# A change to a kernel

A Trainium2 kernel in Tile for eight cores. Each change is traced through the code before it is run; then its result is given, and at the end why.

## The inputs

From the reference program:

~~~python
D_MODEL = 1024
BATCH = 1
SEQ = 512
DEPTH = 1
HEAD_DIM = 64
MIX_WIDTH = D_MODEL
DIFF_VDIM = 2 * HEAD_DIM
DIFF_HEADS = (MIX_WIDTH // 2) // DIFF_VDIM
SB_HEADS = (MIX_WIDTH // 2) // HEAD_DIM
DIFF_QK = DIFF_HEADS * 2 * HEAD_DIM
DIFF_V = DIFF_HEADS * DIFF_VDIM
SB_W = SB_HEADS * HEAD_DIM
IN_COLS = 2 * DIFF_QK + DIFF_V + 3 * SB_W
Q_BLOCK = 128
N_GROUPS = 4
EXPERTS_PER_GROUP = 8
TOP_K_IN_GROUP = 2
D_EXPERT = 256
N_MOD = 6
EPS = 1e-6
kernel_name = "hymba_diff_stickbreak_hmoe_block"
_drawn_inputs = setup_float32
def setup_float32(seed: int = 0) -> dict:
    key = jax.random.key(0)
    ks = jax.random.split(key, 24)
    f32 = jnp.float32
    L, D, d = DEPTH, D_MODEL, HEAD_DIM
    G, E, F = N_GROUPS, EXPERTS_PER_GROUP, D_EXPERT
    nrm = lambda k, shape, s: jax.random.normal(k, shape, f32) * s
    return {
        "x": nrm(ks[0], (BATCH, SEQ, D), 1.0),
        "c": nrm(ks[1], (BATCH, D), 1.0),
        "w_ada": nrm(ks[2], (L, D, N_MOD * D), 0.5 * D ** -0.5),
        "b_ada": nrm(ks[3], (L, N_MOD * D), 0.02),
        "g_attn": 1.0 + nrm(ks[4], (L, D), 0.05),
        "w_in": nrm(ks[5], (L, D, IN_COLS), D ** -0.5),
        "q_norm_g": 1.0 + nrm(ks[6], (L, d), 0.05),
        "k_norm_g": 1.0 + nrm(ks[7], (L, d), 0.05),
        "lambda_q1": nrm(ks[8], (L, d), 0.1),
        "lambda_k1": nrm(ks[9], (L, d), 0.1),
        "lambda_q2": nrm(ks[10], (L, d), 0.1),
        "lambda_k2": nrm(ks[11], (L, d), 0.1),
        "diff_out_g": 1.0 + nrm(ks[12], (L, DIFF_VDIM), 0.05),
        "sb_out_g": 1.0 + nrm(ks[13], (L, d), 0.05),
        "w_out": nrm(ks[14], (L, MIX_WIDTH, D), MIX_WIDTH ** -0.5),
        "g_ffn": 1.0 + nrm(ks[15], (L, D), 0.05),
        "w_group": nrm(ks[16], (L, D, G), D ** -0.5),
        "b_group": nrm(ks[17], (L, G), 0.01),
        "w_erouter": nrm(ks[18], (L, G, D, E), D ** -0.5),
        "b_expert": nrm(ks[19], (L, G, E), 0.01),
        "w1": nrm(ks[20], (L, G, E, D, F), D ** -0.5),
        "w3": nrm(ks[21], (L, G, E, D, F), D ** -0.5),
        "w2": nrm(ks[22], (L, G, E, F, D), F ** -0.5),
    }
def setup_float32(seed=0):
    import zlib
    import numpy as np
    out = dict(_drawn_inputs(seed))
    spreads = {}
    factors = {'g_attn': 3.439,
     'q_norm_g': 6.832,
     'k_norm_g': 7.317,
     'lambda_q1': 4.368,
     'lambda_k1': 8.0,
     'lambda_q2': 8.0,
     'diff_out_g': 5.338,
     'sb_out_g': 4.548,
     'g_ffn': 3.164,
     'b_group': 8.0,
     'b_expert': 8.0}
    for name, (base, spread) in spreads.items():
        noise = np.random.default_rng([zlib.crc32(name.encode()), seed]).standard_normal(out[name].shape)
        drawn = base * np.exp(spread * noise) if base else spread * noise
        out[name] = __import__('jax').numpy.asarray(drawn.astype(out[name].dtype))
    for name, factor in factors.items():
        out[name] = (out[name] * factor).astype(out[name].dtype)
    return out
def setup_inputs():
    return {k: jnp.asarray(v).astype(jnp.bfloat16) for k, v in setup_float32(0).items()}
~~~

## The kernel

This version passes the check below.

~~~python
import numpy as np
import ml_dtypes
import concourse.bass as bass
from concourse import mybir
BF = mybir.dt.bfloat16
F32 = mybir.dt.float32
F32R = mybir.dt.float32r
AF = mybir.ActivationFunctionType
ALU = mybir.AluOpType
AX = mybir.AxisListType
GROUPS = [list(range(8))]
NEG = -1.0e30
EPS = 1e-6
CAP = 64
SYNC_DEP = mybir.DependencyInfo(mybir.DependencyClass.Sync, mybir.DependencyReason.DATA)
def input_shard_spec():
    e = (None, ("core_a", "core_b"), "hbm", None, None)
    return {"w1": e, "w3": e, "w2": e}
def _alibi():
    s = np.arange(512)
    t = np.zeros((8, 2, 512))
    for r in range(8):
        slope = 2.0 ** (-2.0 * (r // 2 + 1))
        t[r, 0] = slope * 128 * (s // 128)
        t[r, 1] = slope * (s % 128)
    return t.astype(ml_dtypes.bfloat16)
def kernel(tc, ins, outs):
    nc = tc.nc
    V, S, G, T, SP = nc.vector, nc.scalar, nc.gpsimd, nc.tensor, nc.sync
    pid = nc.partition_id()
    alibi_d = nc.inline_tensor(_alibi(), name="alibi_tab")
    with tc.sbuf_pool(name="sb", bufs=1) as P, tc.psum_pool(name="ps", bufs=7) as PP, tc.psum_pool(name="pw", bufs=1) as PW:
        pools = [P]
        def sb(name, shape, dt=F32):
            return pools[-1].tile(shape, dt, name=name)
        def keep(name, shape, dt=F32):
            return P.tile(shape, dt, name=name)
        def bank(name, dt=F32, n=512):
            return PP.tile([128, n], dt, name=name, tag="bank")
        warm_ps = PW.tile([128, 512], F32, name="warm_ps")
        def keep_warm(n):
            for _ in range(n):
                T.matmul(warm_ps[:], zerob[:, 0:128], warm_rhs[:], start=True, stop=True)
        def after(inst, earlier, why):
            tc.add_manual_dep(inst.ins, earlier.ins.name, SYNC_DEP, reason=why)
        def exchange(out_ap, in_ap, stream=None, **how):
            red = "reduce" in how
            with tc.collective(replica_groups=GROUPS, shared_ins=[in_ap] if red else [], shared_outs=[out_ap], sems=1, stream=stream) as cc:
                (recv,) = cc.sems
                inc = cc.remote_dma_broadcast_einops(out_ap, in_ap, remote_sem=recv, **how)
                cc.wait_inc(recv, inc, acquire=[out_ap], acquire_for_writing=[in_ap] if red else [])
        phase_a = tc.sbuf_pool(name="pa", bufs=1)
        pools.append(phase_a.__enter__())
        cin = keep("cin", [8, 128], BF)
        SP.dma_start(out=cin[:], in_=ins["c"].rearrange("o (k p) -> (o k) p", p=128))
        wada = ins["w_ada"][0]
        wada1 = sb("wada1", [128, 8, 256], BF)
        S.dma_start(out=wada1[:], in_=wada.rearrange("(k p) (j c) -> p k j c", p=128, c=256)[:, :, bass.ds(pid, 1), :].rearrange("p k o c -> p k (o c)"))
        rows = keep("rows", [96, 128], BF)
        V.memset(rows[:], 0.0)
        S.dma_start(out=rows[8:16, :], in_=ins["g_attn"].rearrange("o (k p) -> (o k) p", p=128))
        S.dma_start(out=rows[24:72, :], in_=ins["b_ada"].rearrange("o (k p) -> (o k) p", p=128))
        x = sb("x", [128, 4, 1024], BF)
        xsrc = ins["x"][0].rearrange("(b p) d -> p b d", p=128)
        SP.dma_start(out=x[:, 0:2, :], in_=xsrc[:, 0:2, :])
        SP.dma_start(out=x[:, 2:4, :], in_=xsrc[:, 2:4, :])
        SP.dma_start(out=rows[72:73, 0:64], in_=ins["q_norm_g"][:, :])
        SP.dma_start(out=rows[73:74, 0:64], in_=ins["k_norm_g"][:, :])
        W = sb("W", [128, 8, 448], BF)
        w64 = ins["w_in"][0].rearrange("(k p) (j c) -> p k j c", p=128, c=64)
        w128 = ins["w_in"][0].rearrange("(k p) (j c) -> p k j c", p=128, c=128)
        head = pid // 2
        def colchunk(view, idx):
            return view[:, :, bass.ds(idx, 1), :].rearrange("p k o c -> p k (o c)")
        wload = []
        for i, (c0, c1, view, idx) in enumerate((
            (0, 64, w64, pid + 8), (64, 128, w64, pid + 32), (128, 192, w64, pid), (192, 256, w64, pid + 24),
            (256, 384, w128, head + 8), (384, 448, w64, pid + 40),
        )):
            wload.append(SP.dma_start(out=W[:, :, c0:c1], in_=colchunk(view, idx)))
        onesf = keep("onesf", [128, 128])
        V.memset(onesf[:], 1.0)
        ones = keep("ones", [128, 128], BF)
        V.memset(ones[:], 1.0)
        ones_neg = keep("ones_neg", [128, 128], BF)
        V.memset(ones_neg[:], -1.0)
        zerob = keep("zerob", [128, 128], BF)
        V.memset(zerob[:], 0.0)
        warm_rhs = keep("warm_rhs", [128, 512], BF)
        V.memset(warm_rhs[:], 0.0)
        onesr = keep("onesr", [128, 2], F32R)
        V.tensor_copy(onesr[:], onesf[:, 0:2])
        mhalf = keep("mhalf", [128, 4])
        V.memset(mhalf[:], -0.5)
        epst = keep("epst", [128, 1])
        V.memset(epst[:], EPS)
        colscale = keep("colscale", [128, 1])
        V.memset(colscale[:], 1.0)
        V.memset(colscale[64:128, :], 0.125)
        rows2 = keep("rows2", [16, 128], BF)
        V.memset(rows2[:], 0.0)
        gvec = keep("gvec", [128, 1])
        V.memset(gvec[:], 1.0)
        dummy = keep("dummy", [1, 8])
        behind = []
        def made(name, src, fill, op, base, cm, step, dt=BF):
            t = keep(name, [128, 128], dt)
            inst = G.affine_select(out=t[:], in_=src[:], pattern=[[step, 128]], compare_op=op, fill=fill, base=base, channel_multiplier=cm)
            if behind:
                after(inst, behind[0], "GpSimd is free for the exchange")
            return t
        ident = made("ident", ones, 0.0, ALU.is_equal, 0, 1, -1)
        identf = made("identf", onesf, 0.0, ALU.is_equal, 0, 1, -1, F32)
        ordered = tc.manual_schedule(engines={mybir.EngineType.PE, mybir.EngineType.Activation, mybir.EngineType.DVE})
        ordered.__enter__()
        S.activation(dummy[:, 0:1], epst[0:1, :], AF.Silu)
        keep_warm(4)
        cT_ps = bank("cvec_ps", BF)
        T.transpose(cT_ps[:, 0:8], cin[:], ident[0:8, 0:8])
        sc_f = sb("sc_f", [128, 8])
        S.activation(sc_f[:], cT_ps[:, 0:8], AF.Silu)
        cs = sb("cs", [128, 8, 2], BF)
        V.tensor_copy(cs[:, :, 0], sc_f[:])
        V.tensor_tensor(cs[:, :, 1], sc_f[:], cs[:, :, 0], ALU.subtract)
        def ada(w, m_count, name):
            ps = bank(name + "_ps")
            for m in range(m_count):
                for k in range(8):
                    T.matmul(ps[:, 2 * m:2 * m + 2], w[:, k, m * 128:(m + 1) * 128], cs[:, k, :], start=(k == 0), stop=(k == 7))
            mine = sb(name + "_mine", [128, m_count])
            last = V.tensor_reduce(mine[:], ps[:, 0:2 * m_count].rearrange("p (m t) -> p m t", t=2), axis=AX.X, op=ALU.add)
            return mine, last
        keep_warm(4)
        m1, m1_inst = ada(wada1, 2, "ada1")
        keep_warm(2)
        mod1 = sb("mod1", [128, 8, 2])
        exchange(mod1[:], m1[:], repeat="R p f -> S p R f")
        for d in wload[2:]:
            after(d, m1_inst, "keep the queue short for the exchange")
        behind.append(m1_inst)
        mask_k = made("mask_k", zerob, NEG, ALU.is_gt, 0, -1, 1)
        tri_neg = made("tri_neg", ones_neg, 0.0, ALU.is_ge, 0, 1, -1)
        mask_q = made("mask_q", zerob, NEG, ALU.is_ge, 0, 1, -1)
        tri_lt = made("tri_lt", ones, 0.0, ALU.is_gt, 0, -1, 1)
        hsel = keep("hsel", [128, 2, 4, 16])
        behind_hsel = G.affine_select(out=hsel[:], in_=onesf[:].rearrange("p (a j q) -> p a j q", a=2, j=4), pattern=[[-16, 2], [-32, 4], [-1, 16]], compare_op=ALU.is_equal, fill=0.0, base=0, channel_multiplier=1)
        after(behind_hsel, m1_inst, "GpSimd is free for the exchange")
        psel = keep("psel", [128, 8, 16], BF)
        behind_psel = G.affine_select(out=psel[:], in_=ones[:].rearrange("p (r q) -> p r q", q=16), pattern=[[-16, 8], [-1, 16]], compare_op=ALU.is_equal, fill=0.0, base=0, channel_multiplier=1)
        after(behind_psel, m1_inst, "GpSimd is free for the exchange")
        psum16 = keep("psum16", [128, 16])
        V.tensor_reduce(psum16[:], psel[:].rearrange("p r q -> p q r"), axis=AX.X, op=ALU.add)
        rsum = keep("rsum", [128, 4, 64], BF)
        V.memset(rsum[:], 0.0)
        for b in range(4):
            G.tensor_copy(rsum[:, b, b * 16:(b + 1) * 16], psum16[:])
        iota1 = keep("iota1", [128, CAP], BF)
        G.iota(iota1[:], [[1, CAP]], base=1, channel_multiplier=0, allow_small_or_imprecise_dtypes=True)
        sel8f = keep("sel8f", [8, 8, 128])
        behind_sel8f = G.affine_select(out=sel8f[:], in_=onesf[0:8, 0:1].unsqueeze(2).to_broadcast([8, 8, 128]), pattern=[[-1, 8], [0, 128]], compare_op=ALU.is_equal, fill=0.0, base=0, channel_multiplier=1)
        after(behind_sel8f, m1_inst, "GpSimd is free for the exchange")
        wada2 = sb("wada2", [128, 8, 512], BF)
        SP.dma_start(out=wada2[:], in_=wada.rearrange("(k p) (j c) -> p k j c", p=128, c=512)[:, :, bass.ds(pid + 4, 1), :].rearrange("p k o c -> p k (o c)"))
        late = []
        al = keep("al", [2, 512], BF)
        late.append(SP.dma_start(out=al[:], in_=alibi_d[bass.ds(pid, 1), :, :].rearrange("o a s -> (o a) s")))
        lamr = keep("lamr", [1, 4, 64], BF)
        for j, nm in enumerate(("lambda_q1", "lambda_k1", "lambda_q2", "lambda_k2")):
            late.append(SP.dma_start(out=lamr[:, j, :], in_=ins[nm][:, :]))
        xo = keep("xo", [64, 1024], BF)
        xq = ins["x"][0].rearrange("(b q p) d -> q b p d", q=8, p=16)
        for b in range(4):
            late.append(SP.dma_start(out=xo[b * 16:(b + 1) * 16, :], in_=xq[bass.ds(pid, 1), b, :, :].rearrange("o p d -> (o p) d")))
        late.append(SP.dma_start(out=rows2[0:8, :], in_=ins["g_ffn"].rearrange("o (k p) -> (o k) p", p=128)))
        late.append(SP.dma_start(out=rows2[8:9, :], in_=ins["diff_out_g"][:, :]))
        late.append(SP.dma_start(out=rows2[9:10, 0:64], in_=ins["sb_out_g"][:, :]))
        late.append(SP.dma_start(out=rows2[9:10, 64:128], in_=ins["sb_out_g"][:, :]))
        brow = keep("brow", [1, 36], BF)
        late.append(SP.dma_start(out=brow[:, 0:4], in_=ins["b_group"][:, :]))
        late.append(SP.dma_start(out=brow[:, 4:36], in_=ins["b_expert"].rearrange("o g e -> o (g e)")))
        Wr = keep("Wr", [128, 8, 36], BF)
        late.append(SP.dma_start(out=Wr[:, :, 0:4], in_=ins["w_group"][0].rearrange("(k p) e -> p k e", p=128)))
        for g in range(4):
            late.append(SP.dma_start(out=Wr[:, :, 4 + 8 * g:12 + 8 * g], in_=ins["w_erouter"][0, g].rearrange("(k p) e -> p k e", p=128)))
        for d in late:
            after(d, m1_inst, "keep the queue short for the exchange")
        wout = keep("wout", [128, 8, 1024], BF)
        w1s = [keep(f"w1_{e}", [128, 8, 256], BF) for e in range(4)]
        w3s = [keep(f"w3_{e}", [128, 8, 256], BF) for e in range(4)]
        w2s = [keep(f"w2_{e}", [128, 2, 1024], BF) for e in range(4)]
        xT = sb("xT", [128, 8, 512], BF)
        junk = wada1[:, 0:4, :].rearrange("p k c -> p (k c)")
        junk2 = wada1[:, 4:8, :].rearrange("p k c -> p (k c)")
        ssq = sb("ssq", [128, 4])
        for hf in range(2):
            for kq in range(2):
                tp = bank("xT_ps", BF, 1024)
                for k in range(4):
                    for b in range(2):
                        T.transpose(tp[:, k * 256 + b * 128:k * 256 + (b + 1) * 128], x[:, hf * 2 + b, (kq * 4 + k) * 128:(kq * 4 + k + 1) * 128], ident[:])
                dst = xT[:, kq * 4:kq * 4 + 4, hf * 256:(hf + 1) * 256]
                src = tp[:].rearrange("p (k t) -> p k t", t=256)
                if kq:
                    S.copy(dst, src)
                else:
                    V.tensor_copy(dst, src)
        rT_ps = bank("rT_ps", BF)
        T.transpose(rT_ps[:, 0:96], rows[:], ident[0:96, 0:96])
        rT = keep("rT", [128, 96])
        V.tensor_copy(rT[:], rT_ps[:, 0:96])
        def over_rows(r, n):
            return r.unsqueeze(2).to_broadcast([128, r.shape[1], n])
        m1f = sb("m1f", [128, 16])
        V.tensor_tensor(m1f[:], mod1[:].rearrange("p r f -> p (r f)"), rT[:, 24:40], ALU.add)
        sh_a = m1f[:, 0:8]
        Ga = sb("Ga", [128, 8])
        V.scalar_tensor_tensor(Ga[:], m1f[:, 8:16], 1.0, rT[:, 8:16], op0=ALU.add, op1=ALU.mult)
        Wh = sb("Wh", [128, 8, 256], BF)
        Wl = sb("Wl", [128, 8, 256], BF)
        Wv = sb("Wv", [128, 8, 2, 192], BF)
        def modulated(hi, lo, src, k):
            S.activation(hi, src, AF.Copy, scale=Ga[:, k:k + 1])
            return V.scalar_tensor_tensor(lo, src, Ga[:, k:k + 1], hi, op0=ALU.mult, op1=ALU.subtract)
        def modulated_qk(g):
            cols = slice(g * 128, (g + 1) * 128)
            for k in range(8):
                modulated(Wh[:, k, cols], Wl[:, k, cols], W[:, k, cols], k)
        modulated_qk(0)
        for b in range(4):
            if b % 2 == 0:
                S.activation(junk, x[:, b, :], AF.Square, accum_out=ssq[:, b:b + 1])
            else:
                V.scalar_tensor_tensor(junk2, x[:, b, :], 1.0, x[:, b, :], op0=ALU.mult, op1=ALU.mult, accum_out=ssq[:, b:b + 1])
        rsx = keep("rsx", [128, 4])
        V.tensor_scalar(rsx[:], ssq[:], 1.0 / 1024, EPS, op0=ALU.mult, op1=ALU.add)
        G.tensor_tensor(rsx[:], rsx[:], mhalf[:], ALU.pow)
        diag = sb("diag", [128, 4, 128])
        G.tensor_tensor(diag[:], identf[:].unsqueeze(1).to_broadcast([128, 4, 128]), over_rows(rsx[:], 128), ALU.mult)
        shs = sb("shs", [128, 8, 2], BF)
        V.tensor_copy(shs[:, :, 0], sh_a)
        V.tensor_tensor(shs[:, :, 1], sh_a, shs[:, :, 0], ALU.subtract)
        modulated_qk(1)
        S.activation(dummy[:, 1:2], Wh[0:1, 7, 255:256], AF.Softplus)
        rbc_ps = bank("rbc_ps")
        rbc = sb("rbc", [128, 512])
        big = []
        for hf in range(2):
            big.append(SP.dma_start(out=wout[:, :, hf * 512:(hf + 1) * 512], in_=ins["w_out"][0].rearrange("(k p) d -> p k d", p=128)[:, :, hf * 512:(hf + 1) * 512]))
        for e in range(4):
            big.append(SP.dma_start(out=w1s[e][:], in_=ins["w1"][0, 0, e].rearrange("(k p) f -> p k f", p=128)))
            big.append(SP.dma_start(out=w3s[e][:], in_=ins["w3"][0, 0, e].rearrange("(k p) f -> p k f", p=128)))
        for e in range(4):
            big.append(SP.dma_start(out=w2s[e][:], in_=ins["w2"][0, 0, e].rearrange("(k p) f -> p k f", p=128)))
        qk_ps = [bank("qk_ps0"), bank("qk_ps1")]
        V.scalar_tensor_tensor(gvec[0:64, :], rT[0:64, 72:73], 0.125, rT[0:64, 73:74], op0=ALU.mult, op1=ALU.mult)
        bqk = [sb(f"bqk{g}", [128, 1]) for g in range(2)]
        qf = sb("qf", [128, 512])
        kf = sb("kf", [64, 512])
        kz = sb("kz", [128, 512])
        G.memset(kz[0:64, :], 0.0)
        kn = sb("kn", [128, 512])
        G.memset(kn[64:128, :], 0.0)
        rqk = [sb(f"rqk{g}", [128, 4]) for g in range(2)]
        raw = [sb(f"qk_raw{g}", [128, 512]) for g in range(2)]
        sq = [sb(f"qk_sq{g}", [64, 512], F32R) for g in range(2)]
        def project(g, ks):
            for k in ks:
                T.matmul(qk_ps[g][:], Wh[:, k, g * 128:(g + 1) * 128], xT[:, k, :], start=(k == 0), stop=False)
                T.matmul(qk_ps[g][:], Wl[:, k, g * 128:(g + 1) * 128], xT[:, k, :], start=False, stop=(k == 7))
        def bias(g):
            ps = bank("bias_ps")
            for k in range(8):
                T.matmul(ps[:, 0:2], W[:, k, g * 128:(g + 1) * 128], shs[:, k, :], start=(k == 0), stop=(k == 7))
            V.tensor_reduce(bqk[g][:], ps[:, 0:2], axis=AX.X, op=ALU.add)
            if g:
                V.tensor_scalar(bqk[1][:], bqk[1][:], colscale[:], None, op0=ALU.mult)
        def evac_qk(g):
            if g:
                V.scalar_tensor_tensor(raw[1][:], qk_ps[1][:], colscale[:], rbc[:], op0=ALU.mult, op1=ALU.mult)
                V.tensor_scalar(qf[:], raw[1][:], bqk[1][:], None, op0=ALU.add)
            else:
                V.tensor_tensor(raw[0][:], qk_ps[0][:], rbc[:], ALU.mult)
                V.tensor_scalar(kf[:], raw[0][0:64, :], bqk[0][0:64, :], gvec[0:64, :], op0=ALU.add, op1=ALU.mult)
                V.tensor_scalar(kz[64:128, :], raw[0][64:128, :], bqk[0][64:128, :], None, op0=ALU.add)
            S.activation(sq[g][:], raw[g][0:64, :], AF.Square, bias=bqk[g][0:64, :])
        def stats(g):
            ps = bank("ss_ps")
            for b in range(4):
                T.matmul(ps[:, 2 * b:2 * b + 2], sq[g][:, b * 128:(b + 1) * 128], onesr[0:64, :], start=True, stop=True)
            V.tensor_scalar(rqk[g][:], ps[:, 0:8:2], 1.0 / 64, EPS, op0=ALU.mult, op1=ALU.add)
            G.tensor_tensor(rqk[g][:], rqk[g][:], mhalf[:], ALU.pow)
        def modulated_v(ks):
            for k in ks:
                S.activation(Wv[:, k, 0, :], W[:, k, 256:448], AF.Copy, scale=Ga[:, k:k + 1])
        project(0, range(8))
        modulated_v(range(4))
        project(1, range(5))
        bias(0)
        bias(1)
        for b in range(4):
            T.matmul(rbc_ps[:, b * 128:(b + 1) * 128], onesf[:], diag[:, b, :], start=True, stop=True)
        S.copy(rbc[:], rbc_ps[:])
        evac_qk(0)
        project(1, range(5, 8))
        stats(0)
        modulated_v(range(4, 6))
        evac_qk(1)
        al_ps = bank("al_ps")
        T.matmul(al_ps[:], ones[0:2, :], al[:], start=True, stop=True)
        bv_ps = bank("bv_ps")
        for k in range(8):
            T.matmul(bv_ps[0:2, 0:192], shs[:, k, :], W[:, k, 256:448], start=(k == 0), stop=(k == 7))
        m2, m2_inst = ada(wada2, 4, "ada2")
        mod2 = keep("mod2", [128, 8, 4])
        exchange(mod2[:], m2[:], repeat="R p f -> S p R f")
        dg = sb("dg", [128, 4, 128])
        V.tensor_tensor(dg[:], identf[:].unsqueeze(1).to_broadcast([128, 4, 128]), over_rows(rqk[0][:], 128), ALU.mult)
        zt = [bank("z_ps0"), bank("z_ps1"), bank("z_ps2")]
        zreg = [zt[0][:, 0:512], zt[1][:, 0:384], zt[2][:, 0:256], zt[2][:, 256:384]]
        def z_scores(kb):
            T.matmul(zreg[kb], kz[:, kb * 128:(kb + 1) * 128], qf[:, kb * 128:512], start=(kb < 3), stop=True, skip_group_check=(kb == 3))
            T.matmul(zreg[kb][:, 0:128], ident[:], mask_k[:], start=False, stop=True, skip_group_check=True)
        z_scores(0)
        stats(1)
        z_scores(1)
        rk_ps = bank("rk_ps")
        for b in range(4):
            T.matmul(rk_ps[0:64, b * 128:(b + 1) * 128], onesf[:, 0:64], dg[:, b, :], start=True, stop=True)
        z_scores(2)
        z_scores(3)
        V.tensor_tensor(kn[0:64, :], kf[:], rk_ps[0:64, :], ALU.mult)
        alr = sb("alr", [128, 4, 128])
        alm = sb("alm", [128, 4, 128])
        V.tensor_copy(alr[:].rearrange("p b k -> p (b k)"), al_ps[:])
        G.tensor_tensor(alm[:], alr[:], mask_q[:].unsqueeze(1).to_broadcast([128, 4, 128]), ALU.add)
        bv2 = sb("bv2", [2, 192])
        V.tensor_copy(bv2[:], bv_ps[0:2, 0:192])
        spf, sph, spl = [], [], []
        for kb in range(4):
            f = sb(f"spf{kb}", [128, 512 - kb * 128])
            S.activation(f[:], zreg[kb], AF.Softplus)
            spf.append(f)
        modulated_v(range(6, 8))
        for k in range(8):
            V.scalar_tensor_tensor(Wv[:, k, 1, :], W[:, k, 256:448], Ga[:, k:k + 1], Wv[:, k, 0, :], op0=ALU.mult, op1=ALU.subtract)
        def split_sp(kb):
            w = 512 - kb * 128
            hi = sb(f"sph{kb}", [128, w], BF)
            lo = sb(f"spl{kb}", [128, w], BF)
            S.copy(hi[:], spf[kb][:])
            G.tensor_tensor(lo[:], spf[kb][:], hi[:], ALU.subtract)
            sph.append(hi)
            spl.append(lo)
        lp = keep("lp", [1, 2, 64])
        V.tensor_tensor(lp[:], lamr[:, 0:4:2, :], lamr[:, 1:4:2, :], ALU.mult)
        lsum = keep("lsum", [1, 2])
        V.tensor_reduce(lsum[:], lp[:], axis=AX.X, op=ALU.add)
        S.activation(lsum[:], lsum[:], AF.Exp)
        nl = keep("nl", [1, 1])
        order = (3, 2, 1, 0)
        s_ps = {}
        for qb in order:
            w = (qb + 1) * 128
            s_ps[qb] = bank("s_ps")
            T.matmul(s_ps[qb][:, 0:w], qf[:, qb * 128:w], kn[:, 0:w], start=True, stop=True)
        prs, rls = {}, {}
        def softmax(qb):
            w = (qb + 1) * 128
            ps = s_ps[qb]
            s_ = sb(f"s{qb}", [128, w])
            rq = rqk[1][:, qb:qb + 1]
            if qb:
                V.scalar_tensor_tensor(s_[:, 0:qb * 128], ps[:, 0:qb * 128], rq, alr[:, 0:qb, :].rearrange("p b k -> p (b k)"), op0=ALU.mult, op1=ALU.add)
            V.scalar_tensor_tensor(s_[:, qb * 128:w], ps[:, qb * 128:w], rq, alm[:, qb, :], op0=ALU.mult, op1=ALU.add)
            nm = sb(f"nm{qb}", [128, 1])
            V.tensor_reduce(nm[:], s_[:], axis=AX.X, op=ALU.max, negate=True)
            pr = sb(f"pr{qb}", [128, w])
            l = sb(f"l{qb}", [128, 1])
            S.activation(pr[:], s_[:], AF.Exp, bias=nm[:], accum_out=l[:])
            prs[qb], rls[qb] = pr, l
        softmax(3)
        split_sp(0)
        softmax(2)
        split_sp(1)
        vv = sb("vv", [128, 4, 192])
        bvb = sb("bvb", [128, 192])
        bvb_ps = bank("bvb_ps")
        T.matmul(bvb_ps[:, 0:192], onesf[0:2, :], bv2[:], start=True, stop=True)
        V.tensor_copy(bvb[:], bvb_ps[:, 0:192])
        def values(b):
            ps = bank("v_ps")
            for k in range(8):
                T.matmul(ps[:, 0:384], xT[:, k, b * 128:(b + 1) * 128], Wv[:, k, :, :].rearrange("p t f -> p (t f)"), start=(k == 0), stop=(k == 7))
            V.scalar_tensor_tensor(vv[:, b, :], ps[:, 0:192], rsx[:, b:b + 1], bvb[:], op0=ALU.mult, op1=ALU.add)
            V.scalar_tensor_tensor(vv[:, b, :], ps[:, 192:384], rsx[:, b:b + 1], vv[:, b, :], op0=ALU.mult, op1=ALU.add)
        values(0)
        softmax(1)
        split_sp(2)
        softmax(0)
        split_sp(3)
        for b in (1, 2, 3):
            values(b)
        V.tensor_tensor(nl[:], lsum[:, 1:2], lsum[:, 0:1], ALU.subtract)
        V.tensor_scalar(nl[:], nl[:], -0.2, None, op0=ALU.add)
        def tri(kb):
            w = 512 - kb * 128
            for k2 in range(kb, 4):
                o = (k2 - kb) * 128
                lhs = tri_neg if k2 == kb else ones_neg
                T.matmul(zreg[kb][:, o:w], lhs[:], sph[k2][:, 0:w - o], start=False, stop=True, skip_group_check=True)
                T.matmul(zreg[kb][:, o:w], lhs[:], spl[k2][:, 0:w - o], start=False, stop=True, skip_group_check=True)
        ctx = sb("ctx", [128, 4, 192])
        aT, pTs = [None] * 4, [None] * 4
        def prob_t(qb):
            w = (qb + 1) * 128
            tps = bank("pt_ps")
            for kb in range(qb + 1):
                T.transpose(tps[:, kb * 128:(kb + 1) * 128], prs[qb][:, kb * 128:(kb + 1) * 128], identf[:])
            pT = sb(f"pT{qb}", [128, w])
            V.tensor_copy(pT[:], tps[:, 0:w])
            pTs[qb] = pT
            V.reciprocal(rls[qb][:], rls[qb][:])
        def diff_out(qb):
            po = bank("po_ps")
            for kb in range(qb + 1):
                T.matmul(po[:, 0:128], pTs[qb][:, kb * 128:(kb + 1) * 128], vv[:, kb, 0:128], start=(kb == 0), stop=(kb == qb))
            V.tensor_scalar(ctx[:, qb, 0:128], po[:, 0:128], rls[qb][:], None, op0=ALU.mult)
        def weights(kb):
            a = sb(f"aT{kb}", [128, 512 - kb * 128])
            S.activation(a[:], zreg[kb], AF.Exp)
            aT[kb] = a
        prob_t(3)
        tri(0)
        weights(0)
        prob_t(2)
        tri(1)
        weights(1)
        prob_t(1)
        prob_t(0)
        tri(2)
        tri(3)
        weights(2)
        weights(3)
        for qb in order:
            diff_out(qb)
        S.activation(dummy[:, 3:4], aT[3][0:1, 0:1], AF.Sqrt)
        r2_ps = bank("r2_ps", BF)
        T.transpose(r2_ps[:, 0:16], rows2[:], ident[0:16, 0:16])
        rT2 = keep("rT2", [128, 16])
        V.tensor_copy(rT2[:], r2_ps[:, 0:16])
        gd8 = keep("gd8", [128, 1])
        V.tensor_scalar(gd8[:], rT2[:, 8:9], 0.8, None, op0=ALU.mult)
        nlb_ps = bank("nlb_ps")
        T.matmul(nlb_ps[:, 0:1], onesf[0:1, :], nl[:], start=True, stop=True)
        nlb = keep("nlb", [128, 1])
        V.tensor_copy(nlb[:], nlb_ps[:, 0:1])
        comb = keep("comb", [128, 64])
        V.scalar_tensor_tensor(comb[:], hsel[:, 1, :, :].rearrange("p j q -> p (j q)"), nlb[:], hsel[:, 0, :, :].rearrange("p j q -> p (j q)"), op0=ALU.mult, op1=ALU.add)
        pob = bank("pob_ps")
        for qb in range(4):
            for kb in range(qb + 1):
                o = (qb - kb) * 128
                T.matmul(pob[:, qb * 64:(qb + 1) * 64], aT[kb][:, o:o + 128], vv[:, kb, 128:192], start=(kb == 0), stop=(kb == qb))
        V.tensor_copy(ctx[:, :, 128:192], pob[:, 0:256].rearrange("p (b f) -> p b f", f=64))
        cat = keep("cat", [128, 4, 192])
        exchange(cat[:], ctx[:], rearrange="R (S p) b f -> S (R p) b f", sizes=dict(p=16))
        m2f = keep("m2f", [128, 32])
        V.tensor_tensor(m2f[:], mod2[:].rearrange("p r f -> p (r f)"), rT[:, 40:72], ALU.add)
        gt_a, sh_f, gt_f = m2f[:, 0:8], m2f[:, 8:16], m2f[:, 24:32]
        Gf = keep("Gf", [128, 8])
        V.scalar_tensor_tensor(Gf[:], m2f[:, 16:24], 1.0, rT2[:, 0:8], op0=ALU.add, op1=ALU.mult)
        Wrf = keep("Wrf", [128, 8, 36])
        G.tensor_copy(Wrf[:], Wr[:])
        Wrg = keep("Wrg", [128, 8, 36])
        G.tensor_tensor(Wrg[:], Wrf[:], Gf[:].unsqueeze(2).to_broadcast([128, 8, 36]), ALU.mult)
        browf = keep("browf", [1, 36])
        G.tensor_copy(browf[:], brow[:])
        lc_ps = bank("lc_ps")
        for k in range(8):
            T.matmul(lc_ps[0:1, 0:36], sh_f[:, k:k + 1], Wrf[:, k, :], start=(k == 0), stop=(k == 7))
        V.tensor_tensor(browf[:], browf[:], lc_ps[0:1, 0:36], ALU.add)
        lcb_ps = bank("lcb_ps")
        T.matmul(lcb_ps[0:64, 0:36], onesf[0:1, 0:64], browf[:], start=True, stop=True)
        lcb = keep("lcb", [64, 36])
        V.tensor_copy(lcb[:], lcb_ps[0:64, 0:36])
        xoT = keep("xoT", [128, 8, 64])
        tp = bank("xoT_ps", BF)
        for k in range(8):
            T.transpose(tp[:, k * 64:(k + 1) * 64], xo[:, k * 128:(k + 1) * 128], ident[0:64, 0:64])
        V.tensor_copy(xoT[:].rearrange("p k t -> p (k t)"), tp[:])
        gf_ps = bank("gf_ps")
        T.transpose(gf_ps[0:8, 0:128], gt_f, identf[:])
        gfr = keep("gfr", [8, 128])
        V.tensor_copy(gfr[:], gf_ps[0:8, 0:128])
        pools.pop()
        phase_a.__exit__(None, None, None)
        phase_b = tc.sbuf_pool(name="pb", bufs=1, reuse_waits="tile")
        pools.append(phase_b.__enter__())
        keep_warm(2)
        dT_ps = bank("dT_ps")
        for b in range(4):
            T.matmul(dT_ps[:, b * 64:(b + 1) * 64], cat[:, b, 0:128], comb[:], start=True, stop=True)
        gft = keep("gft", [128, 1024])
        gft_ps = [bank("gft_ps") for _ in range(2)]
        def gate(hf):
            for j in range(4):
                T.matmul(gft_ps[hf][:, j * 128:(j + 1) * 128], sel8f[:, hf * 4 + j, :], gfr[:], start=True, stop=True)
        gate(0)
        nst = sb("nst", [128, 4])
        nsd = sb("nsd", [128, 4])
        for b in range(4):
            bj = sb(f"bj{b}", [128, 64])
            V.scalar_tensor_tensor(bj[:], cat[:, b, 128:192], 1.0, cat[:, b, 128:192], op0=ALU.mult, op1=ALU.mult, accum_out=nst[:, b:b + 1])
        dsq = sb("dsq", [128, 256], F32R)
        S.activation(dsq[:], dT_ps[:, 0:256], AF.Square)
        S.activation(nst[:], nst[:], AF.Sqrt, scale=1.0 / 64, bias=epst[:])
        V.reciprocal(nst[:], nst[:])
        st2_ps = bank("st2_ps")
        for c_ in range(2):
            T.matmul(st2_ps[:, 2 * c_:2 * c_ + 2], dsq[:, c_ * 128:(c_ + 1) * 128], onesr[:], start=True, stop=True)
        gate(1)
        S.activation(nsd[:], st2_ps[:, 0:4], AF.Sqrt, scale=1.0 / 128, bias=epst[:])
        srs = sb("srs", [128, 4, 128])
        hs2 = hsel[:].rearrange("p a j q -> p (a j q)")
        for b in (0, 1):
            S.activation(srs[:, b, :], hs2, AF.Copy, scale=nst[:, b:b + 1])
        for b in (2, 3):
            G.tensor_scalar(srs[:, b, :], hs2, nst[:, b:b + 1], None, op0=ALU.mult)
        V.reciprocal(nsd[:], nsd[:])
        ddg = sb("ddg", [128, 2, 128])
        for c_ in range(2):
            V.tensor_scalar(ddg[:, c_, :], identf[:], nsd[:, 2 * c_:2 * c_ + 1], None, op0=ALU.mult)
        dTs = sb("dTs", [128, 256])
        V.tensor_scalar(dTs[:], dT_ps[:, 0:256], gd8[:], None, op0=ALU.mult)
        sT2_ps = bank("sT2_ps")
        def sb_transpose(b):
            for a_ in range(2):
                T.matmul(sT2_ps[a_ * 64:(a_ + 1) * 64, b * 64:(b + 1) * 64], cat[:, b, 128:192], srs[:, b, a_ * 64:(a_ + 1) * 64], start=True, stop=True)
        db_ps = bank("db_ps")
        for c_ in range(2):
            T.matmul(db_ps[:, c_ * 128:(c_ + 1) * 128], onesf[:], ddg[:, c_, :], start=True, stop=True)
        for b in range(4):
            sb_transpose(b)
        ch = sb("ch", [128, 2, 256], BF)
        cl = sb("cl", [128, 2, 256], BF)
        def chunk(t, j):
            return t[:, j // 4, :].rearrange("f (b i p) -> f b i p", b=4, i=4)[:, :, j % 4, :]
        dn = sb("dn", [128, 256])
        V.tensor_tensor(dn[:], dTs[:], db_ps[:, 0:256], ALU.mult)
        S.activation(ch[:, 0, :], dn[:], AF.Copy)
        S.activation(ch[:, 1, :], sT2_ps[:, 0:256], AF.Copy, scale=rT2[:, 9:10])
        V.tensor_tensor(cl[:, 0, :], dn[:], ch[:, 0, :], ALU.subtract)
        V.scalar_tensor_tensor(cl[:, 1, :], sT2_ps[:, 0:256], rT2[:, 9:10], ch[:, 1, :], op0=ALU.mult, op1=ALU.subtract)
        for hf in range(2):
            S.copy(gft[:, hf * 512:(hf + 1) * 512], gft_ps[hf][:])
        x1 = sb("x1", [128, 8, 64])
        x1b = sb("x1b", [128, 8, 64], BF)
        x1q = sb("x1q", [128, 8, 64], F32R)
        lg_ps = bank("lg_ps")
        sx_ps = bank("sx_ps")
        for dc in range(8):
            ps = bank("wo_ps")
            for i, j in enumerate(range(8)):
                T.matmul(ps[:, 0:64], wout[:, j, dc * 128:(dc + 1) * 128], chunk(ch, j), start=(i == 0), stop=False)
                T.matmul(ps[:, 0:64], wout[:, j, dc * 128:(dc + 1) * 128], chunk(cl, j), start=False, stop=(i == 7))
            V.scalar_tensor_tensor(x1[:, dc, :], ps[:, 0:64], gt_a[:, dc:dc + 1], xoT[:, dc, :], op0=ALU.mult, op1=ALU.add)
            S.activation(x1q[:, dc, :], x1[:, dc, :], AF.Square)
            G.tensor_copy(x1b[:, dc, :], x1[:, dc, :])
        for dc in range(8):
            T.matmul(lg_ps[0:64, 0:36], x1[:, dc, :], Wrg[:, dc, :], start=(dc == 0), stop=(dc == 7))
        for dc in range(8):
            T.matmul(sx_ps[0:64, 0:2], x1q[:, dc, :], onesr[:], start=(dc == 0), stop=(dc == 7))
        rs1 = sb("rs1", [64, 1])
        S.activation(rs1[:], sx_ps[0:64, 0:1], AF.Sqrt, scale=1.0 / 1024, bias=epst[0:64, :])
        V.reciprocal(rs1[:], rs1[:])
        lg = sb("lg", [64, 36])
        V.scalar_tensor_tensor(lg[:], lg_ps[0:64, 0:36], rs1[:], lcb[:], op0=ALU.mult, op1=ALU.add)
        LG = sb("LG", [128, 4, 36])
        exchange(LG[:], lg[:], stream="logits", repeat="R (b p) f -> S (R p) b f", sizes=dict(b=4, p=16))
        tps = []
        for hf in range(2):
            tp = bank("x1t_ps", BF)
            for j in range(4):
                T.transpose(tp[0:64, j * 128:(j + 1) * 128], x1b[:, hf * 4 + j, :], ident[:])
            tps.append(tp)
        pay = sb("pay", [64, 2, 512], BF)
        H = [sb(f"H{hf}", [128, 4, 512], BF) for hf in range(2)]
        S.activation(pay[:, 0, :], tps[0][0:64, :], AF.Copy, scale=rs1[:])
        exchange(H[0][:], pay[:, 0, :], stream="h0", repeat="R (b p) f -> S (R p) b f", sizes=dict(b=4, p=16))
        V.tensor_scalar(pay[:, 1, :], tps[1][0:64, :], rs1[:], None, op0=ALU.mult)
        exchange(H[1][:], pay[:, 1, :], stream="h1", repeat="R (b p) f -> S (R p) b f", sizes=dict(b=4, p=16))
        S.activation(dummy[:, 4:5], rs1[0:1, :], AF.Exp)
        gl = LG[:, :, 0:4]
        gm = sb("gm", [128, 4])
        V.tensor_reduce(gm[:], gl, axis=AX.X, op=ALU.max)
        gd = sb("gd", [128, 4, 4])
        V.tensor_tensor(gd[:], gl, over_rows(gm[:], 4), ALU.subtract)
        ge = sb("ge", [128, 4, 4])
        S.activation(ge[:], gd[:], AF.Exp)
        gdm = sb("gdm", [128, 4, 4])
        V.tensor_scalar(gdm[:], gd[:], -NEG, None, op0=ALU.mult)
        em = sb("em", [128, 4, 32])
        V.tensor_tensor(em[:].rearrange("p b (g e) -> p b g e", e=8), LG[:, :, 4:36].rearrange("p b (g e) -> p b g e", e=8), gdm[:].unsqueeze(3).to_broadcast([128, 4, 4, 8]), ALU.add)
        own = sb("own", [128, 4, 4])
        V.tensor_copy(own[:], em[:, :, bass.ds(pid * 4, 4)])
        t8 = sb("t8", [128, 4, 8])
        for b in range(4):
            V.max(t8[:, b, :], em[:, b, :])
        mk = sb("mk", [128, 4, 4], BF)
        V.tensor_tensor(mk[:], own[:], t8[:, :, 1:2].to_broadcast([128, 4, 4]), ALU.is_ge)
        keep_warm(8)
        pos_ps = bank("pos_ps")
        for b in range(4):
            for b2 in range(b):
                T.matmul(pos_ps[:, b * 4:b * 4 + 4], ones[:], mk[:, b2, :], start=(b2 == 0), stop=False)
            T.matmul(pos_ps[:, b * 4:b * 4 + 4], tri_lt[:], mk[:, b, :], start=(b == 0), stop=True)
        keep_warm(5)
        post = sb("post", [128, 4, 4], BF)
        V.scalar_tensor_tensor(post[:].rearrange("p b e -> p (b e)"), pos_ps[:, 0:16], 1.0, mk[:].rearrange("p b e -> p (b e)"), op0=ALU.add, op1=ALU.mult)
        Sel = sb("Sel", [128, 4, 4, CAP], BF)
        for hf in range(2):
            V.tensor_tensor(Sel[:, 2 * hf:2 * hf + 2, :, :].rearrange("p b e c -> p (b e) c"), iota1[:].unsqueeze(1).to_broadcast([128, 8, CAP]), post[:, 2 * hf:2 * hf + 2, :].rearrange("p b e -> p (b e)").unsqueeze(2).to_broadcast([128, 8, CAP]), ALU.is_equal)
        gsum = sb("gsum", [128, 4])
        V.tensor_reduce(gsum[:], ge[:], axis=AX.X, op=ALU.add)
        e2 = sb("e2", [128, 4])
        V.tensor_tensor(e2[:], t8[:, :, 1], t8[:, :, 0], ALU.subtract)
        S.activation(e2[:], e2[:], AF.Exp)
        wa = sb("wa", [128, 4])
        V.scalar_tensor_tensor(wa[:], e2[:], 1.0, gsum[:], op0=ALU.add, op1=ALU.mult)
        V.reciprocal(wa[:], wa[:])
        wb = sb("wb", [128, 4])
        V.tensor_tensor(wb[:], wa[:], e2[:], ALU.mult)
        V.tensor_tensor(wa[:], wa[:], wb[:], ALU.subtract)
        cw = sb("cw", [128, 4, 4])
        V.tensor_tensor(cw[:], own[:], t8[:, :, 0:1].to_broadcast([128, 4, 4]), ALU.is_equal)
        V.tensor_tensor(cw[:], cw[:], over_rows(wa[:], 4), ALU.mult)
        V.tensor_tensor(cw[:], cw[:], over_rows(wb[:], 4), ALU.add)
        SelW = sb("SelW", [128, 4, 4, CAP], BF)
        for b in range(4):
            G.tensor_tensor(SelW[:, b, :, :], Sel[:, b, :, :], cw[:, b, :].unsqueeze(2).to_broadcast([128, 4, CAP]), ALU.mult)
        S.activation(dummy[:, 5:6], e2[0:1, 0:1], AF.Silu)
        hs = sb("hs", [128, 8, 4 * CAP], BF)
        f1_ps = [bank("f1_ps0"), bank("f1_ps1")]
        def gather(dc):
            ps = bank("hs_ps")
            for b in range(4):
                T.matmul(ps[:, 0:256], H[dc // 4][:, b, (dc % 4) * 128:(dc % 4 + 1) * 128], Sel[:, b, :, :].rearrange("p e c -> p (e c)"), start=(b == 0), stop=(b == 3))
            if dc % 2:
                S.activation(hs[:, dc, :], ps[:, 0:256], AF.Identity, scale=Gf[:, dc:dc + 1], bias=sh_f[:, dc:dc + 1])
            else:
                V.tensor_scalar(hs[:, dc, :], ps[:, 0:256], Gf[:, dc:dc + 1], sh_f[:, dc:dc + 1], op0=ALU.mult, op1=ALU.add)
        def ffn1(k):
            for e in range(4):
                for i, wt in enumerate((w1s[e], w3s[e])):
                    for f in range(2):
                        o = (e * 2 + f) * 64
                        first = k == 0 and e == 0 and f == 0
                        T.matmul(f1_ps[i][:, o:o + 64], wt[:, k, f * 128:(f + 1) * 128], hs[:, k, e * CAP:(e + 1) * CAP], start=first, stop=(k == 7), skip_group_check=True)
        gather(0)
        gather(1)
        for dc in range(2, 8):
            gather(dc)
            ffn1(dc - 2)
        sT = sb("sT", [128, 2, 512], BF)
        sT_ps = bank("sT_ps", BF, 1024)
        for pr_ in range(2):
            for b in range(4):
                T.transpose(sT_ps[:, pr_ * 512 + b * 128:pr_ * 512 + (b + 1) * 128], SelW[:, b, 2 * pr_:2 * pr_ + 2, :].rearrange("p e c -> p (e c)"), ident[:])
        V.tensor_copy(sT[:].rearrange("p a t -> p (a t)"), sT_ps[:])
        ffn1(6)
        ffn1(7)
        hg = sb("hg", [128, 4, 2 * CAP], BF)
        sl = sb("sl", [128, 512])
        for pr_ in range(2):
            c = slice(pr_ * 256, (pr_ + 1) * 256)
            S.activation(sl[:, c], f1_ps[0][:, c], AF.Silu)
            V.tensor_tensor(hg[:, 2 * pr_:2 * pr_ + 2, :].rearrange("p e c -> p (e c)"), sl[:, c], f1_ps[1][:, c], ALU.mult)
        op_ps = bank("op_ps")
        for hf in range(2):
            for j in range(4):
                T.matmul(op_ps[hf * 64:(hf + 1) * 64, j * 128:(j + 1) * 128], x1[:, hf * 4 + j, :], identf[:], start=(j == 0), stop=True, skip_group_check=(j > 0))
        ye = sb("ye", [128, 2, 1024], BF)
        yp = [sb(f"yp{hf}", [128, 4, 512], BF) for hf in range(2)]
        yr = [sb(f"yr{hf}", [128, 4, 512], BF) for hf in range(2)]
        ot = sb("ot", [128, 512], BF)
        of = [sb(f"of{hf}", [128, 4, 512], BF) for hf in range(2)]
        def ffn2(hf):
            c0, c1 = hf * 512, (hf + 1) * 512
            for pr_ in range(2):
                ps = bank("f2_ps")
                for e2_ in range(2):
                    e = pr_ * 2 + e2_
                    for f in range(2):
                        T.matmul(ps[e2_ * 64:(e2_ + 1) * 64, :], hg[:, e, f * CAP:(f + 1) * CAP], w2s[e][:, f, c0:c1], start=(f == 0), stop=(f == 1))
                V.tensor_tensor(ye[:, pr_, c0:c1], ps[:], gft[:, c0:c1], ALU.mult)
        def scatter(hf):
            c0, c1 = hf * 512, (hf + 1) * 512
            for b in range(4):
                ps = bank("sc_ps")
                for pr_ in range(2):
                    T.matmul(ps[:], sT[:, pr_, b * 128:(b + 1) * 128], ye[:, pr_, c0:c1], start=(pr_ == 0), stop=(pr_ == 1))
                if b == 1:
                    V.tensor_copy(yp[hf][:, b, :], ps[:])
                else:
                    S.copy(yp[hf][:, b, :], ps[:])
        def output(hf):
            r = slice(hf * 64, (hf + 1) * 64)
            for b in range(4):
                T.matmul(op_ps[r, :], rsum[:, b, :], yr[hf][:, b, :], start=False, stop=True, skip_group_check=True)
            if hf:
                S.copy(ot[r, :], op_ps[r, :])
            else:
                V.tensor_copy(ot[r, :], op_ps[r, :])
            exchange(of[hf][:], ot[r, :], stream=f"o{hf}", repeat="R (b p) f -> S (R p) b f", sizes=dict(b=4, p=16))
            SP.dma_start(out=outs[0][0].rearrange("(b p) d -> p b d", p=128)[:, :, hf * 512:(hf + 1) * 512], in_=of[hf][:])
        ffn2(0)
        scatter(0)
        ffn2(1)
        exchange(yr[0][:], yp[0][:], stream="y0", rearrange="R (S p) b f -> S (R p) b f", sizes=dict(p=16))
        scatter(1)
        exchange(yr[1][:], yp[1][:], stream="y1", rearrange="R (S p) b f -> S (R p) b f", sizes=dict(p=16))
        output(0)
        output(1)
        ordered.__exit__(None, None, None)
        phase_b.__exit__(None, None, None)
~~~

## The check

Each version is built for the chip and then run in the instruction-level simulator with its race detector on. The run must end, and the outputs must be finite and agree with the reference within bounds. A version can fail by a data race, a semaphore race, a deadlock, NaN or inf, wrong values, a read of memory that it has not written, or a refusal by the build. The simulator fills memory that was never written with NaN and refuses most reads of bytes that still belong to an earlier tile. Tile gives a tile its slot at its first write; tiles of one tag take their slots in the order in which the code first writes them, while other ready work may be reordered; a deadlock over slots is found when the kernel is built.

## Change 1, to the kernel above

~~~diff
--- before.py
+++ after.py
@@ -251,6 +251,8 @@
             big.append(SP.dma_start(out=w3s[e][:], in_=ins["w3"][0, 0, e].rearrange("(k p) f -> p k f", p=128)))
         for e in range(4):
             big.append(SP.dma_start(out=w2s[e][:], in_=ins["w2"][0, 0, e].rearrange("(k p) f -> p k f", p=128)))
+        for d in big:
+            after(d, m1_inst, "keep the queue short for the exchange")
         qk_ps = [bank("qk_ps0"), bank("qk_ps1")]
         V.scalar_tensor_tensor(gvec[0:64, :], rT[0:64, 72:73], 0.125, rT[0:64, 73:74], op0=ALU.mult, op1=ALU.mult)
         bqk = [sb(f"bqk{g}", [128, 1]) for g in range(2)]
@@ -300,29 +302,31 @@
         for b in range(4):
             T.matmul(rbc_ps[:, b * 128:(b + 1) * 128], onesf[:], diag[:, b, :], start=True, stop=True)
         S.copy(rbc[:], rbc_ps[:])
+        lp = keep("lp", [1, 2, 64])
+        V.tensor_tensor(lp[:], lamr[:, 0:4:2, :], lamr[:, 1:4:2, :], ALU.mult)
+        lsum = keep("lsum", [1, 2])
+        V.tensor_reduce(lsum[:], lp[:], axis=AX.X, op=ALU.add)
         evac_qk(0)
         project(1, range(5, 8))
         stats(0)
-        modulated_v(range(4, 6))
+        modulated_v(range(4, 8))
         evac_qk(1)
-        al_ps = bank("al_ps")
-        T.matmul(al_ps[:], ones[0:2, :], al[:], start=True, stop=True)
-        bv_ps = bank("bv_ps")
-        for k in range(8):
-            T.matmul(bv_ps[0:2, 0:192], shs[:, k, :], W[:, k, 256:448], start=(k == 0), stop=(k == 7))
-        m2, m2_inst = ada(wada2, 4, "ada2")
-        mod2 = keep("mod2", [128, 8, 4])
-        exchange(mod2[:], m2[:], repeat="R p f -> S p R f")
         dg = sb("dg", [128, 4, 128])
         V.tensor_tensor(dg[:], identf[:].unsqueeze(1).to_broadcast([128, 4, 128]), over_rows(rqk[0][:], 128), ALU.mult)
+        def low_v(ks):
+            for k in ks:
+                V.scalar_tensor_tensor(Wv[:, k, 1, :], W[:, k, 256:448], Ga[:, k:k + 1], Wv[:, k, 0, :], op0=ALU.mult, op1=ALU.subtract)
+        low_v(range(6))
         zt = [bank("z_ps0"), bank("z_ps1"), bank("z_ps2")]
         zreg = [zt[0][:, 0:512], zt[1][:, 0:384], zt[2][:, 0:256], zt[2][:, 256:384]]
         def z_scores(kb):
             T.matmul(zreg[kb], kz[:, kb * 128:(kb + 1) * 128], qf[:, kb * 128:512], start=(kb < 3), stop=True, skip_group_check=(kb == 3))
             T.matmul(zreg[kb][:, 0:128], ident[:], mask_k[:], start=False, stop=True, skip_group_check=True)
+        al_ps = bank("al_ps")
+        T.matmul(al_ps[:], ones[0:2, :], al[:], start=True, stop=True)
         z_scores(0)
+        z_scores(1)
         stats(1)
-        z_scores(1)
         rk_ps = bank("rk_ps")
         for b in range(4):
             T.matmul(rk_ps[0:64, b * 128:(b + 1) * 128], onesf[:, 0:64], dg[:, b, :], start=True, stop=True)
@@ -333,16 +337,12 @@
         alm = sb("alm", [128, 4, 128])
         V.tensor_copy(alr[:].rearrange("p b k -> p (b k)"), al_ps[:])
         G.tensor_tensor(alm[:], alr[:], mask_q[:].unsqueeze(1).to_broadcast([128, 4, 128]), ALU.add)
-        bv2 = sb("bv2", [2, 192])
-        V.tensor_copy(bv2[:], bv_ps[0:2, 0:192])
         spf, sph, spl = [], [], []
         for kb in range(4):
             f = sb(f"spf{kb}", [128, 512 - kb * 128])
             S.activation(f[:], zreg[kb], AF.Softplus)
             spf.append(f)
-        modulated_v(range(6, 8))
-        for k in range(8):
-            V.scalar_tensor_tensor(Wv[:, k, 1, :], W[:, k, 256:448], Ga[:, k:k + 1], Wv[:, k, 0, :], op0=ALU.mult, op1=ALU.subtract)
+        low_v(range(6, 8))
         def split_sp(kb):
             w = 512 - kb * 128
             hi = sb(f"sph{kb}", [128, w], BF)
@@ -351,10 +351,6 @@
             G.tensor_tensor(lo[:], spf[kb][:], hi[:], ALU.subtract)
             sph.append(hi)
             spl.append(lo)
-        lp = keep("lp", [1, 2, 64])
-        V.tensor_tensor(lp[:], lamr[:, 0:4:2, :], lamr[:, 1:4:2, :], ALU.mult)
-        lsum = keep("lsum", [1, 2])
-        V.tensor_reduce(lsum[:], lp[:], axis=AX.X, op=ALU.add)
         S.activation(lsum[:], lsum[:], AF.Exp)
         nl = keep("nl", [1, 1])
         order = (3, 2, 1, 0)
@@ -382,6 +378,14 @@
         split_sp(0)
         softmax(2)
         split_sp(1)
+        bv_ps = bank("bv_ps")
+        for k in range(8):
+            T.matmul(bv_ps[0:2, 0:192], shs[:, k, :], W[:, k, 256:448], start=(k == 0), stop=(k == 7))
+        m2, m2_inst = ada(wada2, 4, "ada2")
+        mod2 = keep("mod2", [128, 8, 4])
+        exchange(mod2[:], m2[:], repeat="R p f -> S p R f")
+        bv2 = sb("bv2", [2, 192])
+        V.tensor_copy(bv2[:], bv_ps[0:2, 0:192])
         vv = sb("vv", [128, 4, 192])
         bvb = sb("bvb", [128, 192])
         bvb_ps = bank("bvb_ps")
@@ -500,12 +504,7 @@
         dT_ps = bank("dT_ps")
         for b in range(4):
             T.matmul(dT_ps[:, b * 64:(b + 1) * 64], cat[:, b, 0:128], comb[:], start=True, stop=True)
-        gft = keep("gft", [128, 1024])
-        gft_ps = [bank("gft_ps") for _ in range(2)]
-        def gate(hf):
-            for j in range(4):
-                T.matmul(gft_ps[hf][:, j * 128:(j + 1) * 128], sel8f[:, hf * 4 + j, :], gfr[:], start=True, stop=True)
-        gate(0)
+        keep_warm(2)
         nst = sb("nst", [128, 4])
         nsd = sb("nsd", [128, 4])
         for b in range(4):
@@ -518,7 +517,7 @@
         st2_ps = bank("st2_ps")
         for c_ in range(2):
             T.matmul(st2_ps[:, 2 * c_:2 * c_ + 2], dsq[:, c_ * 128:(c_ + 1) * 128], onesr[:], start=True, stop=True)
-        gate(1)
+        keep_warm(2)
         S.activation(nsd[:], st2_ps[:, 0:4], AF.Sqrt, scale=1.0 / 128, bias=epst[:])
         srs = sb("srs", [128, 4, 128])
         hs2 = hsel[:].rearrange("p a j q -> p (a j q)")
@@ -551,8 +550,6 @@
         S.activation(ch[:, 1, :], sT2_ps[:, 0:256], AF.Copy, scale=rT2[:, 9:10])
         V.tensor_tensor(cl[:, 0, :], dn[:], ch[:, 0, :], ALU.subtract)
         V.scalar_tensor_tensor(cl[:, 1, :], sT2_ps[:, 0:256], rT2[:, 9:10], ch[:, 1, :], op0=ALU.mult, op1=ALU.subtract)
-        for hf in range(2):
-            S.copy(gft[:, hf * 512:(hf + 1) * 512], gft_ps[hf][:])
         x1 = sb("x1", [128, 8, 64])
         x1b = sb("x1b", [128, 8, 64], BF)
         x1q = sb("x1q", [128, 8, 64], F32R)
@@ -577,6 +574,11 @@
         V.scalar_tensor_tensor(lg[:], lg_ps[0:64, 0:36], rs1[:], lcb[:], op0=ALU.mult, op1=ALU.add)
         LG = sb("LG", [128, 4, 36])
         exchange(LG[:], lg[:], stream="logits", repeat="R (b p) f -> S (R p) b f", sizes=dict(b=4, p=16))
+        gft = keep("gft", [128, 1024])
+        gft_ps = [bank("gft_ps") for _ in range(2)]
+        def gate(hf):
+            for j in range(4):
+                T.matmul(gft_ps[hf][:, j * 128:(j + 1) * 128], sel8f[:, hf * 4 + j, :], gfr[:], start=True, stop=True)
         tps = []
         for hf in range(2):
             tp = bank("x1t_ps", BF)
@@ -608,7 +610,9 @@
             V.max(t8[:, b, :], em[:, b, :])
         mk = sb("mk", [128, 4, 4], BF)
         V.tensor_tensor(mk[:], own[:], t8[:, :, 1:2].to_broadcast([128, 4, 4]), ALU.is_ge)
-        keep_warm(8)
+        gate(0)
+        gate(1)
+        keep_warm(3)
         pos_ps = bank("pos_ps")
         for b in range(4):
             for b2 in range(b):
@@ -661,6 +665,9 @@
         for dc in range(2, 8):
             gather(dc)
             ffn1(dc - 2)
+            if dc in (3, 5):
+                c = slice(dc // 4 * 512, dc // 4 * 512 + 512)
+                S.copy(gft[:, c], gft_ps[dc // 4][:])
         sT = sb("sT", [128, 2, 512], BF)
         sT_ps = bank("sT_ps", BF, 1024)
         for pr_ in range(2):
~~~

### Trace

**1. Hunks in order.**
- a) Every DMA in `big` gains a dependency on `m1_inst`.
- b) `lp`/`lsum` move ahead of `evac_qk(0)`. `modulated_v(range(4, 8))` replaces the two pieces. `low_v` is new, called for 0..5 and then 6..7. `al_ps` moves just before `z_scores(0)`, and `z_scores(1)` goes before `stats(1)`.
- c) `bv_ps`, `ada2`, the `mod2` exchange and `bv2` move to after `split_sp(1)`.
- d) `gate(0)`/`gate(1)` leave early phase b, with `keep_warm(2)` in their places. `gft` and `gft_ps` are declared after the `LG` exchange, and the gates run after `mk`.
- e) `S.copy(gft[:, c], gft_ps[dc // 4][:])` runs at dc 3 and 5.

**2. Hunk a: can the added edge close a cycle?** `m1_inst` is the DVE reduce of `ada(wada1, ...)`. It needs `wada1` (ACT queue), `cin` (the first SP load) and `ident`. None of these reads `wout`, `w1s`, `w3s` or `w2s`. The edge runs from an earlier instruction to 14 later loads, 2 + 8 + 4. `late` on the same queue waits on `m1_inst` as well, and `m1_inst` waits on nothing behind it. No cycle.

**3. Hunk b, lambda: are the bytes written before the moved read?** `lamr` is filled by four loads in `late`, all created before this point, each covering one row j of `[1, 4, 64]`. The product reads rows 0,2 and 1,3. DVE may stall on those loads, and they wait only on `m1_inst`, which is earlier on DVE. `S.activation(lsum[:], lsum[:], AF.Exp)` still follows the reduce, and `nl` still follows the Exp.

**4. Hunk b, Wv: does `low_v` read a high part not yet made?** `modulated_v(range(4))` writes `Wv[:, 0..3, 0, :]`, and `modulated_v(range(4, 8))` writes 4..7. Both stand before `low_v(range(6))`. First trip k=0 reads slot [0,0], a middle trip k=4 reads [4,0], the last k=5 reads [5,0]. The second call covers 6 and 7. All eight low parts exist before `values(0)`. On ACT the copies come before `sq[1]` and depend only on `W` and `Ga`, so ACT cannot be held by `low_v`. Operands are SBUF bf16 with a `[128,1]` scalar, the same instruction form as the removed loop.

**5. PSUM up to the scores.** The tag `bank` has 7 slots, each taken at first write. By `project(1, range(5))` two are live, qk0 and qk1; the two bias tiles and rbc make five. `evac_qk(0)` frees qk0, `ss_ps` comes and goes, and `evac_qk(1)` frees qk1. First writes then run al, z0, z1, ss, rk, z2. Six are live at most once the earlier ones drain, and every earlier reader is already ahead on DVE or ACT. Could DVE block at `stats(1)`'s `tensor_scalar`? It needs the ss matmuls, which follow z0 and z1; those need `qf` and `kz` from `evac_qk(1)`, earlier on DVE. It proceeds.

The `has_written` bits matter for `z_scores(3)`, which uses `start=False` in the bank of z2. The Trainium skill's PSUM page says a `first_mm` clears the whole bank's bits on the quadrants the matmul writes, and a later matmul overwrites where they are clear. `z_scores(2)` starts that bank and `z_scores(3)` follows it directly, writing columns 256:384, which kb=2 did not touch. The moved z1 has its own bank. The values are right.

**6. Four `s_ps` tiles.** z0, z1, z2 plus four is exactly 7. al must be gone: `V.tensor_copy(alr...)` reads it. rk must be gone: the `kn` product reads it. Both DVE instructions precede the softmax work and depend only on matmuls already passed. Does either wait on an `s_ps` matmul? No, so the fourth slot arrives.

**7. Hunk c: where do `bv_ps` and `ada2_ps` get slots with 7 in use?** DVE has `softmax(3)`, which reads s3 for the last time, then `softmax(2)` for s2. They need `rqk[1]` (GpSimd pow after `stats(1)`), `alr` and `alm`, none of which is behind `bv_ps` on PE. So bv takes a freed slot and ada2 another: z×3, s1, s0, bv, ada2 = 7. `bvb_ps` then needs one. `m2`'s reduce frees ada2 and `V.tensor_copy(bv2[:], ...)` frees bv, both on DVE before the `bvb` copy and waiting only on matmuls already issued. `values(0)` follows with at least one slot free. The 7-slot limit is met without a circle.

**8. Hunk c, data.** `shs`, `W`, `cs` and `wada2` are phase-a tiles with no later writer; `junk` and `junk2` alias `wada1`, not `wada2`. `mod2` is first read by `m2f`, after the `cat` exchange is written, so the exchange still precedes its reader. Does any DVE, ACT or PE work before `m2` depend on `mod2`? `m2f` is its only reader, so each core can send. `split_sp(2)`'s GpSimd subtract does not need `mod2` either. The collective order mod1, mod2, cat is unchanged and identical on all cores. The body of `tc.collective` is not printed; nothing in its arguments changed.

**9. Hunk d: gates.** `sel8f` and `gfr` are `keep` tiles, written before phase b. `gft` remains in `P` with the same size, so there is no growth. The two gate banks are gone from early phase b, which lowers pressure there. `keep_warm` writes only `warm_ps` in its own pool, from zeroed `zerob` and `warm_rhs`. Each gate writes four disjoint 128-column pieces with `start=True`; a later start clears bits, not data, so all 512 columns hold.

**10. Hunk e: slot deadlock while the gates are held?** First writes: x1t×2 (freed by the two `pay` instructions), gft0, gft1, pos (freed by `post`, which `Sel` and hence `gather(0)` needs), hs0, hs1, hs2, f1_0, f1_1. Live at `ffn1(0)`: gft 2 + hs 3 + f1 2 = 7. `gather(3)` needs a slot from hs0 (DVE) or hs1 (ACT); both evacuations stand before the gft copy and depend only on finished gathers. Would strict rotation make f1_1 wait for gft0? Slots come from a free pool; the z tiles of the passing code outlive far more than seven successors, which rotation would not permit. After dc=3 a slot is freed, after dc=5 another, so `sT_ps` and `op_ps` find room.

**11. Indices of the copies.** dc=3: `3 // 4` = 0, columns 0:512 from `gft_ps[0]`. dc=5: 1, columns 512:1024 from `gft_ps[1]`. Both halves are written before `ffn2` reads `gft[:, c0:c1]`. The name `c` is reassigned in the silu loop before its next use. ACT reading fp32 PSUM into SBUF is legal, and the bank is not shared with another live tile.

**12. Weighing.** No fault has been found. The riskiest new access is the pair of gate banks held across the gathers; it is closed by `if dc in (3, 5):` with its copy, together with the count of 7 in step 10. The second risk is the moved `ada2` among full score banks, closed by the earlier DVE reads in `softmax(3)` and `softmax(2)`. The forecast is a pass, with the remaining doubt in the unseen collective code.

Verdict before the run: it passes the check (chance of passing: 90 in 100).

### Result

The version passed the check.

## Why change 1 passed

A near version deadlocked:

~~~text
concourse.bass_interp.DeadlockException: Deadlock detected!
Tile bv_ps_548 (needed by I-549, InstMatmult from kernel.py::364) is waiting for a slot of tag 'bank' of pool 'ps' (bufs=7); all of that tag's slots are held by s_ps_540, s_ps_542, s_ps_544, s_ps_546, z_ps0_498, z_ps1_499, z_ps2_500.
If the tiles on a line above must be live at the same time, raise bufs= for their tag or give some of them another tag.
Core 0, ins I-550, InstMatmult from kernel.py::364 deadlocked waiting for instruction I-549, InstMatmult from kernel.py::364 to start in instruction I-550
[cut]
~~~

From that version to this one:

~~~diff
--- before.py
+++ after.py
@@ -360,12 +360,4 @@
             s_ps[qb] = bank("s_ps")
             T.matmul(s_ps[qb][:, 0:w], qf[:, qb * 128:w], kn[:, 0:w], start=True, stop=True)
-        bv_ps = bank("bv_ps")
-        for k in range(8):
-            T.matmul(bv_ps[0:2, 0:192], shs[:, k, :], W[:, k, 256:448], start=(k == 0), stop=(k == 7))
-        m2, m2_inst = ada(wada2, 4, "ada2")
-        mod2 = keep("mod2", [128, 8, 4])
-        exchange(mod2[:], m2[:], repeat="R p f -> S p R f")
-        bv2 = sb("bv2", [2, 192])
-        V.tensor_copy(bv2[:], bv_ps[0:2, 0:192])
         prs, rls = {}, {}
         def softmax(qb):
@@ -387,4 +379,12 @@
         softmax(2)
         split_sp(1)
+        bv_ps = bank("bv_ps")
+        for k in range(8):
+            T.matmul(bv_ps[0:2, 0:192], shs[:, k, :], W[:, k, 256:448], start=(k == 0), stop=(k == 7))
+        m2, m2_inst = ada(wada2, 4, "ada2")
+        mod2 = keep("mod2", [128, 8, 4])
+        exchange(mod2[:], m2[:], repeat="R p f -> S p R f")
+        bv2 = sb("bv2", [2, 192])
+        V.tensor_copy(bv2[:], bv_ps[0:2, 0:192])
         vv = sb("vv", [128, 4, 192])
         bvb = sb("bvb", [128, 192])
~~~

The tightest place is the `bank` tag, which has 7 slots. The three z tiles stay live until `weights`, and the loop over `order` writes four `s_ps` tiles, so 3 + 4 = 7 slots are taken. `bv_ps` can only get a slot that a softmax frees.

In this version `softmax(3)` and `softmax(2)` are written before `bv_ps = bank("bv_ps")`. Their `V.scalar_tensor_tensor` reads are the last uses of two `s_ps` tiles. They wait on `kn`, `alr`, `alm` and `rqk[1]`, none of which lies behind `bv_ps` on PE. Two slots come free, for `bv_ps` and `ada2_ps`: three z, two s, bv and ada2 make 7 again.

The near version wrote the same block directly after the loop. PE stopped at the first `bv_ps` matmul. Under `tc.manual_schedule`, DVE met the `m2` reduce and the `bv2` copy before any softmax read, and both need matmuls at or behind that stop. The message lists exactly four `s_ps` and three z tiles as holders. The rule, from the code and the message: the reader that frees a slot must not stand behind work that waits for that slot.

In the starting kernel the block's matmuls stood ahead of the z and `s_ps` tiles, and its `bv2` copy ahead of the `s_ps` tiles. Build and simulator runs show nothing about a chip; that is not run.

The trace in hindsight. The forecast was right. Step 7 decided it: "So bv takes a freed slot and ada2 another", with the seven holders recounted correctly and the DVE reads ahead of the block named. One detail in it is false: step 5 takes `kz` from `evac_qk(1)`, but the code writes `kz[64:128, :]` in `evac_qk(0)` and zeroes `kz[0:64, :]` on GpSimd, and only `qf` comes from `evac_qk(1)`. The writes of `kz` are earlier still and wait on nothing behind `z_scores(0)`, so the step's conclusion stands.

Step 10 rested partly on inference when it took slots to come from a free pool; the near version's message, which lists the holders of the tag, supports that. The pass settles the trace's doubt about slots around `gft_ps`, and its doubt about the unprinted collective body as far as this check goes.

To carry over. When a block that takes new PSUM tiles is moved under a fixed engine order, count the tag's live tiles at its first write. Then check that the reads freeing a slot come earlier on their engine than any instruction that depends on the block.
